# A change to a kernel

A Trainium2 kernel in raw Bass. Each change is traced through the code before it is run; then its result is given, and at the end why.

## The inputs

From the reference program:

~~~python
D_MODEL = 1024
BATCH = 1
SEQ = 256
DEPTH = 2
N_MIXERS = 2
N_A = (DEPTH + 1) // 2
N_B = DEPTH // 2
CHUNK = 128
A_WIDTH = D_MODEL
A_GROUPS = 8
A_GROUP_DIM = A_WIDTH // A_GROUPS
N_HEADS = 8
HEAD_DIM = D_MODEL // N_HEADS // 2
V_HEAD_DIM = 2 * HEAD_DIM
QK_WIDTH = N_HEADS * 2 * HEAD_DIM
V_WIDTH = N_HEADS * V_HEAD_DIM
Q_BLOCK = 128
ROT_DIM = HEAD_DIM // 4
ROPE_THETA = 500000.0
D_FF = 4 * D_MODEL
PLE_DIM = 256
MAX_POS_OFFSET = 4096
RMS_EPS = 1e-6
LN_EPS = 1e-5
SUBLN_EPS = 1e-5
DEPTH_2 = 1
RET_HEADS = 4
RET_DK = 128
RET_DV = 256
RET_CHUNK = 128
SWA_HEADS = 8
SWA_KV_HEADS = 2
SWA_DH = 64
WINDOW = 128
D_FF_2 = 4 * D_MODEL
EPS = 1e-6
RET_QK = RET_HEADS * RET_DK
RET_V = RET_HEADS * RET_DV
SWA_Q = SWA_HEADS * SWA_DH
SWA_KV = SWA_KV_HEADS * SWA_DH
IN_SPLITS = (RET_QK, RET_QK, RET_V, RET_V, SWA_Q, SWA_KV, SWA_KV, D_MODEL, D_MODEL)
D_IN = sum(IN_SPLITS)
SPLIT_IDX = tuple(int(i) for i in np.cumsum(IN_SPLITS)[:-1])
_drawn_inputs = setup_inputs
def setup_inputs(seed=0):
    out = dict(first_inputs(seed))
    for name, value in second_inputs(seed + 1).items():
        if name != "x":
            out[name + "_2"] = value
    return out
def setup_inputs(seed=0):
    import zlib
    import numpy as np
    out = dict(_drawn_inputs(seed))
    spreads = {}
    factors = {'g_ple_pre': 4.175,
     'a_ln_g': 3.058,
     'a_ln_b': 7.265,
     'ple_b_gate': 8.0,
     'pre_mix_norm_2': 4.161,
     'sinks_2': 14.173,
     'post_mix_norm_2': 21.217,
     'pre_mlp_norm_2': 68.428,
     'post_mlp_norm_2': 99.488}
    for name, (base, spread) in spreads.items():
        noise = np.random.default_rng([zlib.crc32(name.encode()), seed]).standard_normal(out[name].shape)
        drawn = base * np.exp(spread * noise) if base else spread * noise
        out[name] = __import__('jax').numpy.asarray(drawn.astype(out[name].dtype))
    for name, factor in factors.items():
        out[name] = (out[name] * factor).astype(out[name].dtype)
    return out
~~~

## The kernel

This version passes the check below. Parts that the changes do not touch are left out, as marked.

~~~python
import math
from contextlib import ExitStack
import concourse.bass as bass
from concourse import mybir
F32 = mybir.dt.float32
F32R = mybir.dt.float32r
BF16 = mybir.dt.bfloat16
I32 = mybir.dt.int32
ALU = mybir.AluOpType
ACT = mybir.ActivationFunctionType
AX_X = mybir.AxisListType.X
P = 128
D = 1024
KT = D // P
TT = 2
SEQ = TT * P
TILE = 2048
RING = 4
LEAD = 3
BANK = 512
X, Y = 0, 4
GAINS = 3
T_V0, T_U0, T_OUT0, T_PROJ0, T_FFN0, T_GATE0 = 0, 4, 8, 12, 13, 45
T_Q, T_K, T_V, T_WO, T_PROJ1, T_FFN1, T_GATE1 = 49, 53, 57, 61, 65, 66, 98
T_VR, T_GR, T_QR, T_KR, T_QS, T_KVS, T_GATER, T_GATES = 102, 106, 110, 112, 114, 116, 117, 121
T_RET, T_SWA, T_OUT2, T_FFN2, T_END = 125, 129, 131, 135, 167
FFN_TILES = (T_FFN0, T_FFN1, T_FFN2)
FFN_CHUNKS = 8
C_PRE = {0: 0, 1: 9, 2: 13, 3: 18, 4: 26, 5: 30, 6: 34, 7: 48}
C_Y0, C_O1, C_SWA, C_RET, C_MERGED = 5, 22, (38, 43), 39, 44
C_P = {0: 4, 1: 17}
(A_V0, A_OUT0, A_PROJ0, A_FFN0, A_GATE0, A_Q, A_K, A_WO, A_PROJ1, A_FFN1, A_GATE1,
 A_VR, A_GR, A_GATER, A_GATES, A_YS, A_OUT2, A_FFN2) = range(18)
# ... lines 34 to 36 left out
GAIN_PRE = (G_PRE0, G_FPRE0, G_PPRE0, G_PRE1, G_FPRE1, G_PPRE1, G_PRE2, G_FPRE2)
GAIN_POST = (G_POST0, G_FPOST0, G_PPOST0, G_POST1, G_FPOST1, G_PPOST1, G_POST2, G_FPOST2)
def rms_order():
    order = []
    for j in range(9):
        for t in range(2):
            order += [("post", j, t)] * (j >= 1) + [("pre", j, t)] * (j <= 7)
    return {key: n for n, key in enumerate(order)}
RMS = rms_order()
SSQ = {key: n + 1 + sum(k[0] == "pre" for k in list(RMS)[:n + 1]) for key, n in RMS.items()}
HEADS = 8
ROT = 16
LAMBDA_INIT = 0.8 - 0.6 * math.exp(-0.3)
RET_HEADS, RET_DV = 4, 256
SWA_HEADS, SWA_DH = 8, 64
SLOPES = [2.0 ** (-8.0 / SWA_HEADS * (h + 1)) for h in range(SWA_HEADS)]
RMS_EPS, LN_EPS, SUBLN_EPS, RET_EPS = 1e-6, 1e-5, 1e-5, 1e-6
ROUND_MAGIC = 1.5 * 2.0 ** 23
TWO_PI_PARTS = (6.28125, 0.0019350051879882812, 3.0199159819567e-07)
K_ID, K_DIST, K_CAUSAL, K_DECAY, K_TRIU, K_FREQ, K_END = 0, 128, 512, 640, 1664, 1792, 1800
def build(nc, a, out):
    ctx = ExitStack()
    with ctx:
        def sb(name, shape, dt=F32):
            return ctx.enter_context(nc.sbuf_tensor(name, shape, dt))
        def sem(name):
            return ctx.enter_context(nc.semaphore(name))
# ... lines 64 to 73 left out
        scratch = sb("scratch", [P, 1536])
        xn = sb("xn", [P, TT, D])
        junk = sb("junk", [P, 2, D], BF16)
        gain = sb("gain", [P, GAINS, D])
# ... lines 78 to 80 left out
        ms = sb("ms", [P, 2, len(RMS)])
        rstd = sb("rstd", [P, len(RMS)])
# ... lines 83 to 94 left out
        trig_arg = sb("trig_arg", [P, 2, 2, 8])
        trig_n = sb("trig_n", [P, 2, 8])
        trig = sb("trig", [P, 2, 2, 8])
        ps = ctx.enter_context(nc.psum_tensor("ps", [P, 8, BANK], F32))
        relu = scratch[:, 0:1024].rearrange("p (b c) -> p b c", b=2)
        squared = scratch[:, 1024:1536]
        ident = cst[:, K_ID:K_ID + P]
        def flat(x):
            return x.rearrange("p a c -> p (a c)")
        def pair(x, t):
            return x[:, t, :].rearrange("p (b c) -> p b c", b=2)
        def half_of(x, t, b):
            return x[:, t, b * BANK:b * BANK + BANK]
        def h_halves(j, t, b):
            return 4 * (j - 1) + 2 * t + b + 1
        def acc_pair(acc, t):
            return ps[:, acc + 2 * t:acc + 2 * t + 2, :]
        def bank4(b):
            return ps[:, b, :].rearrange("p (k c) -> p k c", k=4)
        def act_part(x, t, b):
            return x[:, 4 * b:4 * b + 4, t * P:t * P + P]
        def xn_bank(b):
            return flat(xn[:, :, :])[:, b * BANK:b * BANK + BANK]
        def repeat(x, n):
            return x.unsqueeze(1).broadcast_to([P, n, x.shape[1]])
        v0 = arena[:, 0:2048].rearrange("p (t c) -> p t c", t=TT)
        proj = arena[:, 0:2048].rearrange("p (t c) -> p t c", t=TT)
# ... lines 122 to 136 left out
        sig_r = arena[:, 0:2048].rearrange("p (t c) -> p t c", t=TT)
        sig_s = arena[:, 2048:4096].rearrange("p (t c) -> p t c", t=TT)
# ... lines 139 to 173 left out
        def rows_out(w, c0, n):
            return [w[:, c:c + 256].rearrange("(k p) c -> p k c", p=P) for c in range(c0, c0 + n, 256)]
        def split_high(act, T, lap=0):
# ... lines 177 to 180 left out
        def split_low(dve, T, lap=0):
# ... lines 182 to 192 left out
            def load_all(T, tiles):
                for n, src in enumerate(tiles):
                    load(T + n, src)
# ... lines 196 to 201 left out
                def dyn(v, n):
                    return v[bass.ds(n, 1)].rearrange("o p k q -> (o p) k q")
# ... lines 204 to 249 left out
        def _(pool):
# ... lines 251 to 260 left out
            def load_gain(n):
                if n >= GAINS:
                    pool.wait_ge(*freed[n - GAINS])
                pool.dma_start(gain[:, n % GAINS, :], gains[n].broadcast_to([P, D])).then_inc(
                    gain_loaded[n % GAINS], 16)
            def load_p(layer):
                pool.dma_start(ptok[:, :, :], a["p"][layer, 0].rearrange("(t p) c -> p t c", p=P)).then_inc(
                    p_loaded, 16)
            added = [0]
            def to_dev(dst, with_eps, src, eps, scale=1.0):
                added[0] += 1
                pool.tensor_scalar(with_eps, src, scale, eps, ALU.mult, ALU.add).then_inc(eps_added, 1)
                pool.wait_ge(eps_added, added[0])
                return pool.tensor_tensor(dst, with_eps, minus_half[:, 0:src.shape[1]], ALU.pow)
            def rms(j, t):
                for kind in (("post",) if j >= 1 else ()) + (("pre",) if j <= 7 else ()):
                    n = RMS[kind, j, t]
                    pool.wait_ge(ssq_made, SSQ[kind, j, t])
                    src = ms[:, 0, n:n + 1]
                    if kind == "pre":
                        pool.tensor_tensor(src, src, ms[:, 1, n:n + 1], ALU.add).then_inc(halves_added, 1)
                        pool.wait_ge(halves_added, 2 * j + t + 1)
                    to_dev(rstd[:, n:n + 1], ms[:, 1, n:n + 1], src, RMS_EPS).then_inc(rstd_made, 1)
            load_gain(0)
            load_p(0)
            pool.dma_start(cst[:, P:], a["consts"][:, P:]).then_inc(const_loaded, 16)
            pool.dma_start(ws_raw, a["a_w_s"][0].rearrange("g t s -> t g s")).then_inc(ws_loaded, 16)
            pool.dma_start(bs, a["a_b_s"].rearrange("a g t -> a (g t)").broadcast_to([P, D])
                           .rearrange("p (g c) -> p g c", g=8)).then_inc(ws_loaded, 16)
            pool.memset(minus_half[:, :], -0.5).then_inc(consts_set, 1)
            pool.wait_ge(consts_set, 1)
            for t in range(TT):
                rms(0, t)
            for n, name in enumerate(("b_lam_q1", "b_lam_q2", "b_lam_k1", "b_lam_k2")):
                pool.dma_start(vecs[:, 64 * n:64 * n + 64], a[name].broadcast_to([P, 64])).then_inc(vec_loaded, 16)
            pool.dma_start(vecs[:, 256:384], a["b_subln_g"].broadcast_to([P, P])).then_inc(vec_loaded, 16)
            pool.dma_start(vecs[:, 384:392], a["sinks_2"].broadcast_to([P, 8])).then_inc(vec_loaded, 16)
            pool.dma_start(pos_i[:, :], a["positions"].rearrange("a (t p) -> p (a t)", p=P),
                           allow_slow_non_contiguous=True).then_inc(vec_loaded, 16)
            load_gain(1)
            load_gain(2)
            pool.wait_ge(pt_made, 1)
            load_p(1)
            for t in range(TT):
                pool.wait_ge(v_var, t + 1)
                to_dev(dev[:, t:t + 1], mv_eps[:, t:t + 1], mv[:, t, 1:2], LN_EPS).then_inc(v_dev, 1)
            load_gain(3)
# ... lines 308 to 352 left out
        def _(act):
            split = [0]
            def splits_through(T):
                while split[0] <= min(T, T_END - 1):
                    split_high(act, split[0])
                    split[0] += 1
            def convert(step, src, dst, made, value):
                act.wait_ge(made, value)
                act.copy(dst, src).then_inc(acth_made, 1)
            def convert_transposed(first, acc, made, value):
                for t in range(TT):
                    for b in range(2):
                        convert(first + 2 * t + b, bank4(acc + 2 * t + b), act_part(acth, t, b),
                                made, value + 2 * t + b + 1)
            def wait_product(n, T, t):
                if t == 0:
                    act.wait_ge(acc_done, n + 1)
                else:
                    act.wait_ge(tile_used, T + 1)
            def squares_post(j, t, src):
                n = RMS["post", j, t]
                if n >= 2:
                    act.wait_ge(ssq_made, SSQ["post", j, t] - 2)
                act.activation(pair(junk, n % 2), src, ACT.Square, scale=1 / 32,
                               accum_out=ms[:, 0, n:n + 1]).then_inc(ssq_made, 1)
            def squares_pre(j, t):
                n = RMS["pre", j, t]
                for b in range(2):
                    if j >= 1:
                        act.wait_ge(h_made, h_halves(j, t, b))
                    if n >= 1:
                        act.wait_ge(ssq_made, SSQ["pre", j, t] - 2 + b)
                    act.activation(half_of(junk, n % 2, b), half_of(h, t, b), ACT.Square, scale=1 / 32,
                                   accum_out=ms[:, b, n:n + 1]).then_inc(ssq_made, 1)
            def boundary(j, T, ready=None, beside=True):
                for t in range(TT):
                    if j >= 1:
                        ready(t)
                        squares_post(j, t, acc_pair(Y, t))
                    else:
                        act.wait_ge(x_loaded[t], 16)
                    splits_through(T + 2 * t)
                    squares_pre(j, t)
                    splits_through(T + 1 + t + (t and beside))
                    for b in range(2):
                        convert(C_PRE[j] + 2 * t + b, bank4(Y + 2 * t + b), act_part(acth, t, b),
                                xt_made, 4 * j + 2 * t + b + 1)
                splits_through(T + 3)
            def product_ready(n, T):
                return lambda t: wait_product(n, T, t)
            def hidden(T, half, n, lap=0):
                act.wait_ge(tile_used, T + 1 + 4 * lap)
                if not isinstance(n, int) or n >= 2:
                    act.wait_ge(hidl_made, n - 1)
                act.activation(relu[:, half, :], ps[:, X + half, :], ACT.Relu).then_inc(relu_made, 1)
                act.wait_ge(relu_made, n + 1)
                act.activation(hidh[:, half, :], relu[:, half, :], ACT.Square).then_inc(hidh_made, 1)
            def projection(layer, product, T):
                for t in range(TT):
                    wait_product(product, T, t)
                    act.copy(pair(proj, t), acc_pair(X, t)).then_inc(proj_made, 1)
            def ffn(f):
                T, n = FFN_TILES[f], 16 * f
                splits_through(T + 3)
                hidden(T, 0, n)
                splits_through(T + 4)
                hidden(T + 1, 1, n + 1)
                splits_through(T + 5)
                def chunk(lap, last=False):
                    split_high(act, T + 6, lap)
                    hidden(T + 3, 0, n + 2 + 2 * lap, lap)
                    split_high(act, T + 7, lap)
                    if not last:
                        split_high(act, T + 8, lap)
                    hidden(T + 5, 1, n + 3 + 2 * lap, lap)
                    if not last:
                        split_high(act, T + 9, lap)
                last = f == 2
                with act.Fori(0, FFN_CHUNKS - 1 - last) as lap:
                    chunk(lap)
                if last:
                    chunk(FFN_CHUNKS - 2, True)
                split[0] = T + 34
            def sigmoids(layer, t):
                act.wait_ge(gate_in, 2 * layer + t + 1)
                act.activation(xn[:, t, :], xn[:, t, :], ACT.Sigmoid).then_inc(gate_out, 1)
            def gated_boundary(j, T, layer):
                for t in range(TT):
                    sigmoids(layer, t)
                    splits_through(T)
                    act.wait_ge(e_made, 2 * layer + t + 1)
                    squares_post(j, t, pair(xn, t))
                    splits_through(T + 1 + t)
                    squares_pre(j, t)
                    if t == 1:
                        splits_through(T + 3)
                    for b in range(2):
                        convert(C_PRE[j] + 2 * t + b, bank4(Y + 2 * t + b), act_part(acth, t, b),
                                xt_made, 4 * j + 2 * t + b + 1)
            boundary(0, T_V0)
            convert(C_P[0], ps[:, Y, :], flat(ph), pt_made, 1)
            act.wait_ge(trig_in, 1)
            act.activation(trig[:, :, :, :], trig_arg[:, :, :, :], ACT.Sin).then_inc(trig_out, 1)
            act.wait_ge(lam_in, 1)
            act.activation(lam[:, 130:132], lam[:, 128:130], ACT.Exp).then_inc(lam_out, 1)
            for t in range(TT):
                wait_product(A_V0, T_V0 + 3, t)
                act.activation(pair(v0, t), acc_pair(X, t), ACT.Gelu_apprx_tanh).then_inc(v_gelu, 1)
                splits_through(T_U0 + (2, 3)[t])
            for j in range(4):
                act.wait_ge(tile_used, T_U0 + j + 1)
                act.activation(ut[:, j, :], ps[:, Y + j, :], ACT.Gelu_apprx_tanh).then_inc(u_gelu, 1)
                splits_through(T_U0 + j + LEAD + 1)
                for b in range(4 if j == 3 else 0):
                    convert(C_Y0 + b, xn_bank(b), flat(acth[:, 2 * b:2 * b + 2, :]), y_made, b + 1)
            boundary(1, T_PROJ0, product_ready(A_OUT0, T_OUT0 + 3), beside=False)
            projection(0, A_PROJ0, T_PROJ0)
            ffn(0)
            boundary(2, T_GATE0, product_ready(A_FFN0, T_FFN0 + 31))
            convert(C_P[1], ps[:, X + 2, :], flat(ph), pt_made, 2)
            splits_through(T_GATE0 + 3)
            gated_boundary(3, T_Q, 0)
            splits_through(T_Q + 3)
            for t in range(TT):
                wait_product(A_Q, T_Q + 3, t)
                act.copy(pair(qtok, t), acc_pair(Y, t)).then_inc(q_copied, 1)
                splits_through(T_K + (2, 3)[t])
            for t in range(TT):
                wait_product(A_K, T_K + 3, t)
                act.copy(pair(xn, t), acc_pair(X, t)).then_inc(k_copied, 1)
                splits_through(T_V + (2, 3)[t])
            for b in range(4):
                act.wait_ge(kt_psum, b + 1)
                act.copy(flat(kt_[:, 2 * b:2 * b + 2, :]), ps[:, X + b, :]).then_inc(kt_made, 1)
            def copy_v(n):
                act.wait_ge(tile_used, T_V + 2 * n + 2)
                act.copy(v1[:, :, n * BANK:n * BANK + BANK], ps[:, Y:Y + 2, :]).then_inc(v_copied, 1)
            copy_v(0)
            def exponentials(i):
# ... lines 492 to 504 left out
            def copy_attnt(i):
                act.wait_ge(attnt_psum, i + 1)
                if i >= 2:
                    act.wait_ge(o_psum, i - 1)
                act.copy(attnt[:, i % 2, :], ps[:, Y + 2 + i % 2, 0:384]).then_inc(attnt_made, 1)
            def copy_o(i):
                act.wait_ge(o_psum, i + 1)
                for t in range(TT):
                    last = act.activation(junk[:, t, P * i:P * i + P], ps[:, Y + 2 + i % 2, P * t:P * t + P],
                                          ACT.Square, accum_out=o_ms[:, 0, i, t:t + 1])
                last.then_inc(o_var, 1)
                act.copy(o1[:, :, P * i:P * i + P],
                         ps[:, Y + 2 + i % 2, 0:256].rearrange("p (t c) -> p t c", t=2)).then_inc(o_copied, 1)
            def convert_o(half):
                for t in range(TT):
                    n = 2 * half + t
                    convert(C_O1 + n, bank4((X if half else Y) + t), act_part(acth, t, half), o_trans, n + 1)
            for i in range(HEADS + 2):
# ... lines 523 to 526 left out
                if 1 <= i <= HEADS:
                    copy_attnt(i - 1)
                if i == HEADS + 1:
                    convert_o(0)
                if i >= 2:
                    copy_o(i - 2)
                if i >= 3:
                    splits_through(min(T_WO + i - 3, T_WO + 3))
            convert_o(1)
            boundary(4, T_PROJ1, product_ready(A_WO, T_WO + 3), beside=False)
            projection(1, A_PROJ1, T_PROJ1)
            ffn(1)
            boundary(5, T_GATE1, product_ready(A_FFN1, T_FFN1 + 31))
            splits_through(T_GATE1 + 3)
            gated_boundary(6, T_VR, 1)
            splits_through(T_VR + 3)
            for t in range(TT):
                wait_product(A_VR, T_VR + 3, t)
                act.copy(pair(vr, t), acc_pair(Y, t)).then_inc(vr_made, 1)
                splits_through(T_GR + (2, 3)[t])
            for t in range(TT):
                wait_product(A_GR, T_GR + 3, t)
                act.activation(pair(xn, t), acc_pair(X, t), ACT.Silu).then_inc(silu_made, 1)
                splits_through(T_QR + (2, 3)[t])
            for j in range(4):
                act.wait_ge(tile_used, T_QR + j + 1)
                dst = qrt if j < 2 else krt
                act.copy(flat(dst[:, 2 * (j % 2):2 * (j % 2) + 2, :]), ps[:, Y + j, :]).then_inc(qrt_made, 1)
                splits_through(T_QR + j + 1 + LEAD)
            for j in range(2):
                act.wait_ge(tile_used, T_QS + j + 1)
                act.copy(flat(qst[:, 2 * j:2 * j + 2, :]), ps[:, Y + j, :]).then_inc(qs_made, 1)
                splits_through(T_QS + j + 1 + LEAD)
            act.wait_ge(tile_used, T_KVS + 1)
            act.copy(flat(kvt), ps[:, Y + 2, :]).then_inc(kv_made, 1)
            def window_exp(i):
                s = i % 2
                act.wait_ge(win_in, i + 1)
                for blk, (lo, hi) in enumerate(((0, 128), (128, 384))):
                    act.activation(win[:, s, lo:hi], win[:, s, lo:hi], ACT.Exp, bias=soft[:, s, 2 + blk:3 + blk],
                                   scale=0.125, accum_out=soft[:, s, 4 + blk:5 + blk])
                act.activation(soft[:, s, 6:8], soft[:, s, 2:4], ACT.Exp,
                               bias=vecs[:, 384 + i:385 + i]).then_inc(win_exp, 1)
            def copy_wint(i):
                act.wait_ge(wint_psum, i + 1)
                if i >= 2:
                    act.wait_ge(wo_psum, i - 1)
                act.copy(wint[:, i % 2, :], ps[:, Y + 2, 0:384]).then_inc(wint_made, 1)
            for i in range(SWA_HEADS + 2):
                if i < SWA_HEADS:
                    splits_through(T_GATER + i + LEAD)
                if i == 0:
                    act.wait_ge(vs_psum, 1)
                    act.copy(flat(vs), ps[:, Y + 3, 0:256]).then_inc(vs_made, 1)
                if i == 3:
                    for t in range(TT):
                        wait_product(A_GATER, T_GATER + 3, t)
                        act.activation(pair(sig_r, t), acc_pair(X, t), ACT.Sigmoid).then_inc(sigr_made, 1)
                if i == 7:
                    for t in range(TT):
                        wait_product(A_GATES, T_GATES + 3, t)
                        act.activation(pair(sig_s, t), acc_pair(X, t), ACT.Sigmoid).then_inc(sigs_made, 1)
                if i < SWA_HEADS:
                    window_exp(i)
                if i == 8:
                    convert_transposed(C_RET, X, ret_trans, 0)
                if i >= 2:
                    copy_wint(i - 2)
# ... lines 595 to 597 left out
            convert(C_SWA[1], ps[:, Y + 3, :], hidh[:, 1, :], wo_psum, 8)
            splits_through(T_OUT2)
            for t in range(TT):
                for b in range(2):
                    convert(C_MERGED + 2 * t + b, bank4(X + 2 * t + b), act_part(acth, t, b), merged_trans,
                            2 * t + b + 1)
                splits_through(T_OUT2 + (2, 3)[t])
            boundary(7, T_FFN2, product_ready(A_OUT2, T_OUT2 + 3), beside=False)
            ffn(2)
            for t in range(TT):
                wait_product(A_FFN2, T_FFN2 + 31, t)
                squares_post(8, t, acc_pair(Y, t))
        @block.vector
        def _(dve):
            split = [0]
            chain = [0]
            def splits_through(T):
                while split[0] <= min(T, T_END - 1):
                    split_low(dve, split[0])
                    split[0] += 1
            def link(ins):
                chain[0] += 1
                ins.then_inc(dve_chain, 1)
                dve.wait_ge(dve_chain, chain[0])
            def gained(n):
                dve.wait_ge(gain_loaded[n % GAINS], 16 * (n // GAINS + 1))
            def convert(step, src, high_part, low_part):
                dve.wait_ge(acth_made, step + 1)
                dve.tensor_tensor(low_part, src, high_part.bitcast(F32), ALU.subtract).then_inc(actl_made, 1)
            def convert_transposed(first, acc):
                for t in range(TT):
                    for b in range(2):
                        convert(first + 2 * t + b, bank4(acc + 2 * t + b), act_part(acth, t, b),
                                act_part(actl, t, b))
            def add_to_h(j, t, from_psum=True):
                g = GAIN_POST[j - 1]
                gained(g)
                n = RMS["post", j, t]
                dve.wait_ge(rstd_made, n + 1)
                for b in range(2):
                    src = ps[:, Y + 2 * t + b, :] if from_psum else half_of(xn, t, b)
                    chain[0] += 1
                    dve.scalar_tensor_tensor(half_of(xn, t, b), src, rstd[:, n:n + 1], half_of(gain, g % GAINS, b),
                                             ALU.mult, ALU.mult).then_inc(dve_chain, 1)
                for b in range(2):
                    dve.wait_ge(dve_chain, chain[0] - 1 + b)
                    dve.tensor_tensor(half_of(h, t, b), half_of(h, t, b), half_of(xn, t, b), ALU.add).then_inc(
                        h_made, 1)
            def norm_h(j, t):
                g = GAIN_PRE[j]
                gained(g)
                n = RMS["pre", j, t]
                if j >= 1:
                    dve.wait_ge(h_made, h_halves(j, t, 1))
                dve.wait_ge(rstd_made, n + 1)
                for b in range(2):
                    dve.scalar_tensor_tensor(half_of(xn, t, b), half_of(h, t, b), rstd[:, n:n + 1],
                                             half_of(gain, g % GAINS, b), ALU.mult, ALU.mult).then_inc(xn_made, 1)
            def convert_tile(first, acc, t):
                for b in range(2):
                    convert(first + 2 * t + b, bank4(acc + 2 * t + b), act_part(acth, t, b), act_part(actl, t, b))
            def boundary(j, T, beside=True):
                for t in range(TT):
                    if j >= 1:
                        add_to_h(j, t)
                    splits_through(T + 2 * t)
                    norm_h(j, t)
                    splits_through(T + 1 + t + (t and beside))
                    convert_tile(C_PRE[j], Y, t)
                splits_through(T + 3)
            def gated_boundary(j, T, layer, product, last_tile, bias):
                gained(bias)
                for t in range(TT):
                    if t == 0:
                        dve.wait_ge(acc_done, product + 1)
                    else:
                        dve.wait_ge(tile_used, last_tile + 1)
                    dve.tensor_tensor(pair(xn, t), acc_pair(Y, t), pair(gain, bias % GAINS), ALU.add).then_inc(
                        gate_in, 1)
                    dve.wait_ge(gate_out, 2 * layer + t + 1)
                    dve.wait_ge(proj_made, 2 * layer + t + 1)
                    dve.tensor_tensor(xn[:, t, :], xn[:, t, :], proj[:, t, :], ALU.mult).then_inc(e_made, 1)
                    splits_through(T)
                    add_to_h(j, t, from_psum=False)
                    splits_through(T + 1 + t)
                    norm_h(j, t)
                    splits_through(T + 1 + 2 * t)
                    convert_tile(C_PRE[j], Y, t)
            def hidden(half, n):
                dve.wait_ge(relu_made, n + 1)
                if not isinstance(n, int) or n >= 1:
                    dve.wait_ge(hidl_made, n)
                dve.tensor_tensor(squared, relu[:, half, :], relu[:, half, :], ALU.mult).then_inc(squared_made, 1)
                dve.wait_ge(squared_made, n + 1)
                dve.wait_ge(hidh_made, n + 1)
                dve.tensor_tensor(hidl[:, half, :], squared, hidh[:, half, :].bitcast(F32),
                                  ALU.subtract).then_inc(hidl_made, 1)
            def ffn(f):
                T, n = FFN_TILES[f], 16 * f
                splits_through(T + 3)
                hidden(0, n)
                splits_through(T + 4)
                hidden(1, n + 1)
                splits_through(T + 5)
                def chunk(lap, last=False):
                    split_low(dve, T + 6, lap)
                    hidden(0, n + 2 + 2 * lap)
                    split_low(dve, T + 7, lap)
                    if not last:
                        split_low(dve, T + 8, lap)
                    hidden(1, n + 3 + 2 * lap)
                    if not last:
                        split_low(dve, T + 9, lap)
                last = f == 2
                with dve.Fori(0, FFN_CHUNKS - 1 - last) as lap:
                    chunk(lap)
                if last:
                    chunk(FFN_CHUNKS - 2, True)
                split[0] = T + 34
# ... lines 717 to 835 left out
            def combine(i):
                s = i % 2
                dve.wait_ge(prob_made, i + 1)
                if i >= 2:
                    dve.wait_ge(attnt_psum, i - 1)
                link(dve.reciprocal(soft[:, s, 12:16], soft[:, s, 8:12]))
                link(dve.tensor_scalar(soft[:, s, 13:16:2], soft[:, s, 13:16:2], lam[:, 133:134], None, ALU.mult))
                for blk, (lo, hi) in enumerate(((0, 128), (128, 384))):
                    last = dve.tensor_scalar(prob[:, s, 1, lo:hi], prob[:, s, 1, lo:hi],
                                             soft[:, s, 13 + 2 * blk:14 + 2 * blk], None, ALU.mult)
                link(last)
                for blk, (lo, hi) in enumerate(((0, 128), (128, 384))):
                    last = dve.scalar_tensor_tensor(attn[:, s, lo:hi], prob[:, s, 0, lo:hi],
                                                    soft[:, s, 12 + 2 * blk:13 + 2 * blk], prob[:, s, 1, lo:hi],
                                                    ALU.mult, ALU.add)
                last.then_inc(attn_made, 1)
            def norm_o(i):
                dve.wait_ge(o_dev, i + 1)
                dve.wait_ge(o_copied, i + 1)
                for t in range(TT):
                    o_head = o1[:, t, P * i:P * i + P]
                    last = dve.scalar_tensor_tensor(o_head, o_head, o_ms[:, 2, i, t:t + 1], vecs[:, 256:384],
                                                    ALU.mult, ALU.mult)
                last.then_inc(o_normed, 1)
            def convert_o(half):
                for t in range(TT):
                    convert(C_O1 + 2 * half + t, bank4((X if half else Y) + t), act_part(acth, t, half),
                            act_part(actl, t, half))
            maxima(0)
            for i in range(HEADS):
                if i + 1 < HEADS:
                    maxima(i + 1)
                combine(i)
                if i >= 3:
                    norm_o(i - 3)
                    splits_through(min(T_WO + i - 3, T_WO + 3))
            norm_o(5)
            norm_o(6)
            convert_o(0)
            norm_o(7)
            convert_o(1)
            boundary(4, T_PROJ1, beside=False)
# ... lines 878 to 947 left out
            for t in range(TT):
                dve.wait_ge(sigr_made, 2)
                dve.wait_ge(sigs_made, 2)
                if t == 0:
                    dve.wait_ge(acc_done, A_YS + 1)
                else:
                    dve.wait_ge(tile_used, T_SWA + 2)
                dve.tensor_tensor(pair(xn, t), pair(sig_r, t), acc_pair(X, t), ALU.mult)
                link(dve.tensor_tensor(pair(sig_s, t), pair(sig_s, t), acc_pair(Y, t), ALU.mult))
                dve.tensor_tensor(xn[:, t, :], xn[:, t, :], sig_s[:, t, :], ALU.add).then_inc(merged_made, 1)
                convert_tile(C_MERGED, X, t)
                splits_through(T_OUT2 + (2, 3)[t])
            boundary(7, T_FFN2, beside=False)
            ffn(2)
            for t in range(TT):
                add_to_h(8, t)
        @block.tensor
        def _(pe):
            def half_product(T, t, oph, opl, k0, acc, start=False, stop=False, signal=False, lap=0):
                pe.wait_ge(low_made, T + 1 + 4 * lap)
                wh = high[:, T % RING, :].rearrange("p (k c) -> p k c", k=2)
# ... lines 969 to 977 left out
                if t == 1:
                    last.then_inc(tile_used, 1)
                elif signal:
                    last.then_inc(acc_done, 1)
            def product(T, oph, opl, k0, acc, start=False, stop=False, signal=False, lap=0):
                for t in range(TT):
                    half_product(T, t, oph, opl, k0, acc, start, stop, signal, lap)
            def run(T, count, t, acc, oph=acth, opl=actl, lo=0, hi=None, signal=True, ready=None):
                for j in range(lo, count if hi is None else hi):
                    if ready:
                        pe.wait_ge(actl_made, ready + j + 1)
                    half_product(T + j, t, oph, opl, 2 * j, acc, start=(j == 0), stop=(j == count - 1),
                                 signal=(signal and j == count - 1))
# ... lines 991 to 1001 left out
            def transpose_tile(tok, acc, t, ready, value, made, halves=False):
                for b in range(2):
                    pe.wait_ge(ready, value - (1 - b if halves else 0))
                    for k in range(4):
                        f = (4 * b + k) * P
                        last = pe.transpose(ps[:, acc + 2 * t + b, k * P:k * P + P], tok[:, t, f:f + P], ident)
                    last.then_inc(made, 1)
            def turn(j, t):
                transpose_tile(xn, Y, t, xn_made, 4 * j + 2 * t + 2, xt_made, halves=True)
            def converted(first, t):
                pe.wait_ge(actl_made, first + 2 * t + 2)
# ... lines 1013 to 1023 left out
            def hid(x, half):
                return x[:, half, :].rearrange("p (k c) -> p k c", k=2)
# ... lines 1026 to 1028 left out
            def ffn(f):
                T, n = FFN_TILES[f], 16 * f
                if f < 2:
                    pe.wait_ge(proj_made, 2 * f + 1)
                up(T, 0, n)
                up(T + 1, 1, n + 1)
                down(T + 2, 0, n, start=True)
                with pe.Fori(0, FFN_CHUNKS - 2) as lap:
                    up(T + 3, 0, n + 2 + 2 * lap, lap)
                    down(T + 4, 1, n + 1 + 2 * lap, lap=lap)
                    up(T + 5, 1, n + 3 + 2 * lap, lap)
                    down(T + 6, 0, n + 2 + 2 * lap, lap=lap)
                up(T + 27, 0, n + 14)
                down(T + 28, 1, n + 13)
                up(T + 29, 1, n + 15)
                for t in range(TT):
                    for half in range(2):
                        pe.wait_ge(hidl_made, n + 15 + half)
                        half_product(T + 30 + half, t, hid(hidh, half), hid(hidl, half), 0, Y, stop=half == 1,
                                     signal=half == 1)
            def turn_p(layer, bank):
                pe.wait_ge(p_loaded, 16 * (layer + 1))
                for k in range(2):
                    for t in range(TT):
                        last = pe.transpose(ps[:, bank, 256 * k + P * t:256 * k + P * t + P],
                                            ptok[:, t, P * k:P * k + P], ident)
                last.then_inc(pt_made, 1)
            def to_ffn(j, layer, T):
                if layer is not None:
                    pe.wait_ge(actl_made, C_P[layer] + 1)
                    for t in range(TT):
                        run(T, 1, t, X, ph, pl)
                turn(j, 1)
                converted(C_PRE[j], 1)
            pe.wait_ge(ident_loaded, 16)
            turn(0, 0)
            converted(C_PRE[0], 0)
            run(T_V0, 4, 0, X, hi=1)
            turn(0, 1)
            run(T_V0, 4, 0, X, lo=1, hi=2)
            turn_p(0, Y)
            pe.wait_ge(ws_loaded, 32)
            for g in range(8):
                last = pe.transpose(ps[:, X + 2 + g // 4, (g % 4) * P:(g % 4) * P + P], ws_raw[:, g, :], ident)
                if g % 4 == 3:
                    last.then_inc(wst_psum, 1)
# ... lines 1075 to 1271 left out
            run(T_RET, 4, 1, X, signal=False, hi=3)
            swah = hidh[:, :, :].rearrange("p b (k c) -> p (b k) c", k=2)
            swal = hidl[:, :, :].rearrange("p b (k c) -> p (b k) c", k=2)
            pe.wait_ge(actl_made, C_SWA[1] + 1)
            run(T_SWA, 2, 0, Y, swah, swal)
            run(T_RET, 4, 1, X, signal=False, lo=3)
            run(T_SWA, 2, 1, Y, swah, swal)
            transpose_tile(xn, X, 0, merged_made, 1, merged_trans)
            converted(C_MERGED, 0)
            run(T_OUT2, 4, 0, Y, hi=3)
            transpose_tile(xn, X, 1, merged_made, 2, merged_trans)
            run(T_OUT2, 4, 0, Y, lo=3)
            converted(C_MERGED, 1)
            run(T_OUT2, 4, 1, Y, hi=3)
            turn(7, 0)
# ... lines 1287 to 1296 left out
    before = np.where(i + P - j < P, i + P - j, far)
# ... lines 1298 to 1308 left out
def kernel(**inputs):
# ... lines 1310 to 1314 left out
    for name, value in {**inputs, "consts": constants()}.items():
        v = np.ascontiguousarray(value)
        arrays[f"in_{name}"] = v
        args[name] = nc.dram_tensor(f"in_{name}", v.shape, mybir.dt.from_np(v.dtype), kind="ExternalInput").ap()
    out = nc.dram_tensor("out_h", (1, SEQ, D), F32, kind="ExternalOutput").ap()
# ... lines 1320 to 1323 left out
~~~

## The check

Each version is built for the chip and then run in the instruction-level simulator with its race detector on. The run must end, and the outputs must be finite and agree with the reference within bounds. A version can fail by a data race, a semaphore race, a deadlock, NaN or inf, wrong values, a read of memory that it has not written, or a refusal by the build. The simulator fills memory that was never written with NaN and refuses most reads of bytes that still belong to an earlier tile.

## Change 1, to the kernel above

~~~diff
--- before.py
+++ after.py
@@ -43,7 +43,6 @@
             order += [("post", j, t)] * (j >= 1) + [("pre", j, t)] * (j <= 7)
     return {key: n for n, key in enumerate(order)}
 RMS = rms_order()
-SSQ = {key: n + 1 + sum(k[0] == "pre" for k in list(RMS)[:n + 1]) for key, n in RMS.items()}
 HEADS = 8
 ROT = 16
 LAMBDA_INIT = 0.8 - 0.6 * math.exp(-0.3)
@@ -98,6 +97,7 @@
         ps = ctx.enter_context(nc.psum_tensor("ps", [P, 8, BANK], F32))
         relu = scratch[:, 0:1024].rearrange("p (b c) -> p b c", b=2)
         squared = scratch[:, 1024:1536]
+        weighed = scratch[:, 0:1024].rearrange("p (b c) -> p b c", b=2)
         ident = cst[:, K_ID:K_ID + P]
         def flat(x):
             return x.rearrange("p a c -> p (a c)")
@@ -275,11 +275,10 @@
             def rms(j, t):
                 for kind in (("post",) if j >= 1 else ()) + (("pre",) if j <= 7 else ()):
                     n = RMS[kind, j, t]
-                    pool.wait_ge(ssq_made, SSQ[kind, j, t])
+                    pool.wait_ge(ssq_made, 2 * n + 2)
                     src = ms[:, 0, n:n + 1]
-                    if kind == "pre":
-                        pool.tensor_tensor(src, src, ms[:, 1, n:n + 1], ALU.add).then_inc(halves_added, 1)
-                        pool.wait_ge(halves_added, 2 * j + t + 1)
+                    pool.tensor_tensor(src, src, ms[:, 1, n:n + 1], ALU.add).then_inc(halves_added, 1)
+                    pool.wait_ge(halves_added, n + 1)
                     to_dev(rstd[:, n:n + 1], ms[:, 1, n:n + 1], src, RMS_EPS).then_inc(rstd_made, 1)
             load_gain(0)
             load_p(0)
@@ -369,31 +368,36 @@
                     act.wait_ge(acc_done, n + 1)
                 else:
                     act.wait_ge(tile_used, T + 1)
-            def squares_post(j, t, src):
-                n = RMS["post", j, t]
+            def square_sum(kind, j, t, b, src):
+                n = RMS[kind, j, t]
                 if n >= 2:
-                    act.wait_ge(ssq_made, SSQ["post", j, t] - 2)
-                act.activation(pair(junk, n % 2), src, ACT.Square, scale=1 / 32,
-                               accum_out=ms[:, 0, n:n + 1]).then_inc(ssq_made, 1)
+                    act.wait_ge(ssq_made, 2 * n + b - 3)
+                act.activation(half_of(junk, n % 2, b), src, ACT.Square, scale=1 / 32,
+                               accum_out=ms[:, b, n:n + 1]).then_inc(ssq_made, 1)
+            def squares_post(j, t, in_psum=True):
+                for b in range(2):
+                    square_sum("post", j, t, b, ps[:, Y + 2 * t + b, :] if in_psum else half_of(xn, t, b))
             def squares_pre(j, t):
-                n = RMS["pre", j, t]
                 for b in range(2):
                     if j >= 1:
                         act.wait_ge(h_made, h_halves(j, t, b))
-                    if n >= 1:
-                        act.wait_ge(ssq_made, SSQ["pre", j, t] - 2 + b)
-                    act.activation(half_of(junk, n % 2, b), half_of(h, t, b), ACT.Square, scale=1 / 32,
-                                   accum_out=ms[:, b, n:n + 1]).then_inc(ssq_made, 1)
-            def boundary(j, T, ready=None, beside=True):
+                    square_sum("pre", j, t, b, half_of(h, t, b))
+            def boundary(j, T, ready=None, beside=True, between=None):
                 for t in range(TT):
                     if j >= 1:
                         ready(t)
-                        squares_post(j, t, acc_pair(Y, t))
+                        squares_post(j, t)
                     else:
                         act.wait_ge(x_loaded[t], 16)
-                    splits_through(T + 2 * t)
+                    if j >= 1:
+                        splits_through(T + 2 * t)
                     squares_pre(j, t)
-                    splits_through(T + 1 + t + (t and beside))
+                    if j == 0:
+                        splits_through(T + 2 * t)
+                    else:
+                        splits_through(T + 1 + t + (t and beside))
+                    if t and between:
+                        between()
                     for b in range(2):
                         convert(C_PRE[j] + 2 * t + b, bank4(Y + 2 * t + b), act_part(acth, t, b),
                                 xt_made, 4 * j + 2 * t + b + 1)
@@ -407,10 +411,12 @@
                 act.activation(relu[:, half, :], ps[:, X + half, :], ACT.Relu).then_inc(relu_made, 1)
                 act.wait_ge(relu_made, n + 1)
                 act.activation(hidh[:, half, :], relu[:, half, :], ACT.Square).then_inc(hidh_made, 1)
-            def projection(layer, product, T):
-                for t in range(TT):
-                    wait_product(product, T, t)
-                    act.copy(pair(proj, t), acc_pair(X, t)).then_inc(proj_made, 1)
+            def projection(product, T):
+                def copies():
+                    for t in range(TT):
+                        wait_product(product, T, t)
+                        act.copy(pair(proj, t), acc_pair(X, t)).then_inc(proj_made, 1)
+                return copies
             def ffn(f):
                 T, n = FFN_TILES[f], 16 * f
                 splits_through(T + 3)
@@ -437,18 +443,19 @@
                 act.wait_ge(gate_in, 2 * layer + t + 1)
                 act.activation(xn[:, t, :], xn[:, t, :], ACT.Sigmoid).then_inc(gate_out, 1)
             def gated_boundary(j, T, layer):
-                for t in range(TT):
-                    sigmoids(layer, t)
-                    splits_through(T)
+                sigmoids(layer, 0)
+                for t in range(TT):
                     act.wait_ge(e_made, 2 * layer + t + 1)
-                    squares_post(j, t, pair(xn, t))
-                    splits_through(T + 1 + t)
+                    squares_post(j, t, in_psum=False)
+                    splits_through(T + 1 + 2 * t)
                     squares_pre(j, t)
-                    if t == 1:
-                        splits_through(T + 3)
+                    splits_through(T + 2 + t)
                     for b in range(2):
                         convert(C_PRE[j] + 2 * t + b, bank4(Y + 2 * t + b), act_part(acth, t, b),
                                 xt_made, 4 * j + 2 * t + b + 1)
+                    if t == 0:
+                        sigmoids(layer, 1)
+                        splits_through(T + 3)
             boundary(0, T_V0)
             convert(C_P[0], ps[:, Y, :], flat(ph), pt_made, 1)
             act.wait_ge(trig_in, 1)
@@ -465,8 +472,8 @@
                 splits_through(T_U0 + j + LEAD + 1)
                 for b in range(4 if j == 3 else 0):
                     convert(C_Y0 + b, xn_bank(b), flat(acth[:, 2 * b:2 * b + 2, :]), y_made, b + 1)
-            boundary(1, T_PROJ0, product_ready(A_OUT0, T_OUT0 + 3), beside=False)
-            projection(0, A_PROJ0, T_PROJ0)
+            boundary(1, T_PROJ0, product_ready(A_OUT0, T_OUT0 + 3), beside=False,
+                     between=projection(A_PROJ0, T_PROJ0))
             ffn(0)
             boundary(2, T_GATE0, product_ready(A_FFN0, T_FFN0 + 31))
             convert(C_P[1], ps[:, X + 2, :], flat(ph), pt_made, 2)
@@ -530,11 +537,10 @@
                     convert_o(0)
                 if i >= 2:
                     copy_o(i - 2)
-                if i >= 3:
-                    splits_through(min(T_WO + i - 3, T_WO + 3))
+                splits_through(T_WO + min(max(i - 1, i < 2 and i), 3))
             convert_o(1)
-            boundary(4, T_PROJ1, product_ready(A_WO, T_WO + 3), beside=False)
-            projection(1, A_PROJ1, T_PROJ1)
+            boundary(4, T_PROJ1, product_ready(A_WO, T_WO + 3), beside=False,
+                     between=projection(A_PROJ1, T_PROJ1))
             ffn(1)
             boundary(5, T_GATE1, product_ready(A_FFN1, T_FFN1 + 31))
             splits_through(T_GATE1 + 3)
@@ -572,20 +578,23 @@
                 if i >= 2:
                     act.wait_ge(wo_psum, i - 1)
                 act.copy(wint[:, i % 2, :], ps[:, Y + 2, 0:384]).then_inc(wint_made, 1)
+            def gate_sigmoid(product, T, t, dst, made):
+                wait_product(product, T, t)
+                act.activation(pair(dst, t), acc_pair(X, t), ACT.Sigmoid).then_inc(made, 1)
             for i in range(SWA_HEADS + 2):
+                if i == 3:
+                    gate_sigmoid(A_GATER, T_GATER + 3, 0, sig_r, sigr_made)
+                if i == 7:
+                    gate_sigmoid(A_GATES, T_GATES + 3, 0, sig_s, sigs_made)
                 if i < SWA_HEADS:
                     splits_through(T_GATER + i + LEAD)
                 if i == 0:
                     act.wait_ge(vs_psum, 1)
                     act.copy(flat(vs), ps[:, Y + 3, 0:256]).then_inc(vs_made, 1)
                 if i == 3:
-                    for t in range(TT):
-                        wait_product(A_GATER, T_GATER + 3, t)
-                        act.activation(pair(sig_r, t), acc_pair(X, t), ACT.Sigmoid).then_inc(sigr_made, 1)
+                    gate_sigmoid(A_GATER, T_GATER + 3, 1, sig_r, sigr_made)
                 if i == 7:
-                    for t in range(TT):
-                        wait_product(A_GATES, T_GATES + 3, t)
-                        act.activation(pair(sig_s, t), acc_pair(X, t), ACT.Sigmoid).then_inc(sigs_made, 1)
+                    gate_sigmoid(A_GATES, T_GATES + 3, 1, sig_s, sigs_made)
                 if i < SWA_HEADS:
                     window_exp(i)
                 if i == 8:
@@ -601,12 +610,12 @@
                 for b in range(2):
                     convert(C_MERGED + 2 * t + b, bank4(X + 2 * t + b), act_part(acth, t, b), merged_trans,
                             2 * t + b + 1)
-                splits_through(T_OUT2 + (2, 3)[t])
+                splits_through(T_OUT2 + 3)
             boundary(7, T_FFN2, product_ready(A_OUT2, T_OUT2 + 3), beside=False)
             ffn(2)
             for t in range(TT):
                 wait_product(A_FFN2, T_FFN2 + 31, t)
-                squares_post(8, t, acc_pair(Y, t))
+                squares_post(8, t)
         @block.vector
         def _(dve):
             split = [0]
@@ -629,20 +638,24 @@
                     for b in range(2):
                         convert(first + 2 * t + b, bank4(acc + 2 * t + b), act_part(acth, t, b),
                                 act_part(actl, t, b))
-            def add_to_h(j, t, from_psum=True):
+            def add_to_h(j, t, in_psum=True):
                 g = GAIN_POST[j - 1]
                 gained(g)
                 n = RMS["post", j, t]
+                for b in range(2):
+                    src = ps[:, Y + 2 * t + b, :] if in_psum else half_of(xn, t, b)
+                    chain[0] += 1
+                    if t:
+                        dve.wait_ge(h_made, h_halves(j, 0, b))
+                    if in_psum:
+                        dve.wait_ge(ssq_made, 2 * n + b + 1)
+                    dve.tensor_tensor(weighed[:, b, :], src, half_of(gain, g % GAINS, b), ALU.mult).then_inc(
+                        dve_chain, 1)
                 dve.wait_ge(rstd_made, n + 1)
                 for b in range(2):
-                    src = ps[:, Y + 2 * t + b, :] if from_psum else half_of(xn, t, b)
-                    chain[0] += 1
-                    dve.scalar_tensor_tensor(half_of(xn, t, b), src, rstd[:, n:n + 1], half_of(gain, g % GAINS, b),
-                                             ALU.mult, ALU.mult).then_inc(dve_chain, 1)
-                for b in range(2):
                     dve.wait_ge(dve_chain, chain[0] - 1 + b)
-                    dve.tensor_tensor(half_of(h, t, b), half_of(h, t, b), half_of(xn, t, b), ALU.add).then_inc(
-                        h_made, 1)
+                    dve.scalar_tensor_tensor(half_of(h, t, b), weighed[:, b, :], rstd[:, n:n + 1], half_of(h, t, b),
+                                             ALU.mult, ALU.add).then_inc(h_made, 1)
             def norm_h(j, t):
                 g = GAIN_PRE[j]
                 gained(g)
@@ -658,8 +671,7 @@
                     convert(first + 2 * t + b, bank4(acc + 2 * t + b), act_part(acth, t, b), act_part(actl, t, b))
             def boundary(j, T, beside=True):
                 for t in range(TT):
-                    if j >= 1:
-                        add_to_h(j, t)
+                    add_to_h(j, t)
                     splits_through(T + 2 * t)
                     norm_h(j, t)
                     splits_through(T + 1 + t + (t and beside))
@@ -667,22 +679,25 @@
                 splits_through(T + 3)
             def gated_boundary(j, T, layer, product, last_tile, bias):
                 gained(bias)
-                for t in range(TT):
-                    if t == 0:
-                        dve.wait_ge(acc_done, product + 1)
-                    else:
-                        dve.wait_ge(tile_used, last_tile + 1)
+                def biased(t):
+                    dve.wait_ge(*((tile_used, last_tile + 1) if t else (acc_done, product + 1)))
                     dve.tensor_tensor(pair(xn, t), acc_pair(Y, t), pair(gain, bias % GAINS), ALU.add).then_inc(
                         gate_in, 1)
+                biased(0)
+                for t in range(TT):
                     dve.wait_ge(gate_out, 2 * layer + t + 1)
                     dve.wait_ge(proj_made, 2 * layer + t + 1)
                     dve.tensor_tensor(xn[:, t, :], xn[:, t, :], proj[:, t, :], ALU.mult).then_inc(e_made, 1)
-                    splits_through(T)
-                    add_to_h(j, t, from_psum=False)
-                    splits_through(T + 1 + t)
+                    dve.wait_ge(e_made, 2 * layer + t + 1)
+                    add_to_h(j, t, in_psum=False)
+                    splits_through(T + 3 * t)
                     norm_h(j, t)
-                    splits_through(T + 1 + 2 * t)
+                    if t == 0:
+                        biased(1)
                     convert_tile(C_PRE[j], Y, t)
+                    if t == 0:
+                        splits_through(T + 2)
+                splits_through(T + 3)
             def hidden(half, n):
                 dve.wait_ge(relu_made, n + 1)
                 if not isinstance(n, int) or n >= 1:
@@ -868,7 +883,7 @@
                 combine(i)
                 if i >= 3:
                     norm_o(i - 3)
-                    splits_through(min(T_WO + i - 3, T_WO + 3))
+                splits_through(T_WO + min(max(i - 1, i < 2 and i), 3))
             norm_o(5)
             norm_o(6)
             convert_o(0)
@@ -955,8 +970,9 @@
                 dve.tensor_tensor(pair(xn, t), pair(sig_r, t), acc_pair(X, t), ALU.mult)
                 link(dve.tensor_tensor(pair(sig_s, t), pair(sig_s, t), acc_pair(Y, t), ALU.mult))
                 dve.tensor_tensor(xn[:, t, :], xn[:, t, :], sig_s[:, t, :], ALU.add).then_inc(merged_made, 1)
+                splits_through(T_OUT2 + 3 * t)
                 convert_tile(C_MERGED, X, t)
-                splits_through(T_OUT2 + (2, 3)[t])
+                splits_through(T_OUT2 + 2)
             boundary(7, T_FFN2, beside=False)
             ffn(2)
             for t in range(TT):
@@ -1063,9 +1079,8 @@
             pe.wait_ge(ident_loaded, 16)
             turn(0, 0)
             converted(C_PRE[0], 0)
-            run(T_V0, 4, 0, X, hi=1)
+            run(T_V0, 4, 0, X, hi=2)
             turn(0, 1)
-            run(T_V0, 4, 0, X, lo=1, hi=2)
             turn_p(0, Y)
             pe.wait_ge(ws_loaded, 32)
             for g in range(8):
@@ -1275,8 +1290,9 @@
             pe.wait_ge(actl_made, C_SWA[1] + 1)
             run(T_SWA, 2, 0, Y, swah, swal)
             run(T_RET, 4, 1, X, signal=False, lo=3)
-            run(T_SWA, 2, 1, Y, swah, swal)
+            run(T_SWA, 2, 1, Y, swah, swal, hi=1)
             transpose_tile(xn, X, 0, merged_made, 1, merged_trans)
+            run(T_SWA, 2, 1, Y, swah, swal, lo=1)
             converted(C_MERGED, 0)
             run(T_OUT2, 4, 0, Y, hi=3)
             transpose_tile(xn, X, 1, merged_made, 2, merged_trans)
~~~

### Trace

1. The hunks in order.
   - `SSQ` goes.
   - `weighed` is a new view of `scratch[:, 0:1024]`, the same bytes as `relu`.
   - Pool `rms` waits on `ssq_made` 2n+2 and adds the two `ms` halves for every kind (`halves_added` n+1).
   - ACT: squares go by halves through `square_sum`. `boundary` gets new split places for j = 0 and a `between` hook. `projection` becomes that hook. `gated_boundary` is reordered. WO splits come earlier, gate sigmoids of t=0 move ahead of splits, and OUT2 splits come earlier.
   - DVE: `add_to_h` weighs into `weighed` before the rstd wait. `boundary` loses `if j >= 1`. `gated_boundary` moves `biased(1)` ahead. WO and OUT2 splits move.
   - PE: V0 tile 1 runs before `turn(0, 1)`. SWA tile 1 of t=1 runs after the first merged transpose.

2. Counts of `ssq_made`. Each n now gives two increments, so half b of n is number 2n+b+1. First n=0: 1, 2. A middle one, `("post",1,0)`, is n=2: 5, 6. The last is n=31 (16 pre + 16 post): 63, 64. Pool waits 2n+2, which is the second half. Among the square sums, junk slot n%2, half b, was last written by n-2 as increment 2(n-2)+b+1 = 2n+b-3, exactly `act.wait_ge(ssq_made, 2 * n + b - 3)`. Only ACT increments in the printed lines. These counts agree.

3. Pool. `halves_added` rises once per `rms` item; the order post, pre per (j,t) is the order of `RMS`, so n+1 is right. `ms[:, 1, n]` is read by the add, the add is waited for, then `to_dev` overwrites it. All of this is SBUF, legal for Pool.

4. Does `weighed` overwrite live `relu`? At boundary 2, t=0, DVE first waits `ssq_made` 2n+b+1. ACT issues that square after `acc_done` of the FFN, whose PE products waited `hidl_made` n+15+half. `hidl_made` follows both reads of relu (`squared_made`, `hidh_made`). So the relu bytes are dead. In the other direction, the first relu of the next FFN waits `tile_used`, thus the up product, thus converts, thus `norm_h`'s h_made wait, which covers the last reads of `weighed`.

5. Reuse of `weighed` between t=0 and t=1. `dve.wait_ge(h_made, h_halves(j, 0, b))` is 4(j-1)+b+1, the completion of the read of that half. Between boundaries, `norm_h(j,1)` waits `h_halves(j,1,1)` = 4j, so all earlier reads are done. The gated case has no ssq wait but follows boundary 2 or 5 the same way. RAW: `chain[0]` rises twice, and waits chain-1 and chain come before each use.

6. PSUM collision: ACT squares bank Y+2t+b, DVE multiplies from that bank. The Trainium skill's PSUM page says ACT and DVE on one bank and quadrant collide, reads included. DVE waits for half b to complete; while ACT squares half 1, DVE reads the bank of half 0. Different banks. The gated source is SBUF.

7. The new STT takes `weighed` and `h` from SBUF with a [P,1] rstd, output h. Gain is still read before h_made. Legal and ordered; the value (y·gain)·rstd + h is the same up to rounding.

8. Removed guard: `boundary(0, ...)` on DVE would evaluate `RMS["post", 0, t]`, which has no key. Is it called? `norm_h` keeps `if j >= 1`, so `norm_h(0, t)` is called from somewhere, but the DVE start lies in the left-out lines 717 to 835. Printed DVE calls are 4 and 7. This cannot be decided from printed lines; it remains a risk.

9. ACT start. t=0: squares, split 0, convert after PE's `turn(0, 0)`. t=1: squares, splits to 2, then convert. PE's `run(T_V0, 4, 0, X, hi=2)` needs splits 0 and 1. ACT's split 1 depends on `x_loaded[1]` and on tile 0's converts, never on `turn(0, 1)`. No cycle.

10. `between`. ACT at t=1 waits for PROJ before converting t=1. In `to_ffn` PE runs the projection before `turn(j, 1)`, and tile T_PROJ is split at t=0. No cycle. `proj` is in `arena`; the wait on the finished OUT0 or WO product precedes this write, so older mixer data has been consumed. PE's `proj_made` 2f+1 still guards X and X+1.

11. Gated boundary, T=49. ACT t=0: sigmoid 0, e_made, squares, splits to 50, pre squares, split 51, convert. A ring of 4 makes 50 need tile 46 and 51 need 47. The earlier code also needed 50 before the pre squares; 51 comes after them, so it no longer holds back `turn(3, 0)`. DVE's `biased(1)` waits for tile 48's t=1 product before converting t=0. If PE left that product behind `converted(.., 0)` there would be a cycle, but those PE lines are left out. In the printed merge section, PE finishes the outstanding t=1 product before `converted`.
   `biased(1)` writes `xn[:, 1]` and reads Y+2, Y+3; `turn(3, 0)` uses `xn[:, 0]` and Y, Y+1. Disjoint. ACT `sigmoids(layer, 1)` follows its t=0 converts and DVE waits gate_out only after its own, so the pair progresses.

12. WO splits: i=0 gives +0, i=1 gives +1, i=2 gives +1, i=3 gives +2, i=4 gives +3, then 3. +0 and +1 need T_V and T_V+1 used, which `copy_v(0)` waits for (T_V+2). +2 and +3 need the second V half, placed in left-out lines. On DVE, i=1 waits for ACT's end of i=1, which needs attnt 0, produced from combine(0): done already.

13. Gates in the window loop. At i=3, `acc_done` of GATER needs tile +3, split at i=0. At i=7, GATES needs tile +7, split at i=4. Neither needs the split that now follows. Sigmoid t=0 reads X, X+1 while t=1 writes X+2, X+3.

14. Merge. ACT's split 134 at t=0 needs tile 130 used; PE runs SWA `lo=1` right after the first transpose, before `converted(C_MERGED, 0)`. DVE's wait `tile_used` 131 is met the same way. DVE splits 131 before converting t=0, then 132 and 133, then 134 before converting t=1; PE uses 131 to 133, transposes t=1, then 134. The transpose hits X and X+1, the open group Y+2 and Y+3, so its `has_written` bits are left alone.

15. Every printed wait closes. The riskiest new access is `weighed` over `relu` and the Y bank read before rstd, closed by `dve.wait_ge(ssq_made, 2 * n + b + 1)`. What is left are the unseen DVE prologue and unseen PE order around the gates and V. A pass is the forecast.

Verdict before the run: it passes the check (chance of passing: 73 in 100).

### Result

The version passed the check.

## Why change 1 passed

A near version failed with a data race:

~~~text
RaceCondition: Single-core race (core 0)
WRITE(scratch) without proper synchronization with prior op READ(scratch) which is DVE instruction #694, but this WRITE is only synchronized with DVE instructions through #693.
Prior Instruction I-2880 : DVE TensorScalarPtr wait:S[dve_chain]>=134 out=[dt.float32@h_set:[[2048, 128], [1, 512]]] in=[dt.float32@scratch_set:[[1536, 128], [1, 512]], dt.float32@rstd_set+30:[[32, 128], [1, 1]], dt.float32@h_set:[[2048, 128], [1, 512]]] op0=AluOpType.mult reverse0=False op1=AluOpType.add reverse1=False apply_transpose=False is_tensor_scalar_addr=False is_scalar_tensor_tensor=True is_tensor_tensor_scan=False negate_second_output=False  update:S[h_made]++1
[cut]
~~~

From that version to this one:

~~~diff
--- before.py
+++ after.py
@@ -646,4 +646,6 @@
                     src = ps[:, Y + 2 * t + b, :] if in_psum else half_of(xn, t, b)
                     chain[0] += 1
+                    if t:
+                        dve.wait_ge(h_made, h_halves(j, 0, b))
                     if in_psum:
                         dve.wait_ge(ssq_made, 2 * n + b + 1)
~~~

The change could most easily have broken at the reuse of `weighed` in `add_to_h`. The old code kept each t's product in its own `half_of(xn, t, b)`. The new code gives t=0 and t=1 the same bytes, `weighed[:, b, :]`. The multiply of t=1 may overwrite them only after the t=0 `scalar_tensor_tensor` has read them, and `dve.wait_ge(h_made, h_halves(j, 0, b))` waits for that instruction's own increment.

For j from 1 to 7, `norm_h(j, 0)` comes between the two and already waits `h_halves(j, 0, 1)`. At j=8 the tail is only `add_to_h(8, t)`, with no `norm_h`.

The near version lacks exactly these two lines, and its message lands there. `rstd_set+30` is n=30, the key `("post", 8, 0)`. The unshifted scratch and `h` operands are half 0. The pending read is therefore the t=0, b=0 update, I-2880. The cut message does not print the write; it is likely the t=1, b=0 multiply. The added wait for that half is 4·7+0+0+1 = 29, which I-2880's `h_made` increment supplies.

The deciding rule: a DVE write over bytes that an earlier DVE instruction reads needs a wait covering that read or an explicit drain between them, and issue order does not count.

The trace in hindsight. The forecast was right. Step 5 decided it: it quoted the `h_made` wait and its value. It did not say that for j up to 7 `norm_h(j, 0)` covers the reuse anyway, so that the line matters at j=8. Step 15 ranked the `ssq_made` wait as the riskiest closure, while the near version failed on the `h_made` one.

One wording in step 11 is false: it says that split 51 "no longer holds back `turn(3, 0)`". The old ACT code reached split 51 only at t=1, through `splits_through(T + 1 + t)`, after its t=0 squares and converts, so it did not hold back that turn before either. In the new order split 51 follows the t=0 pre squares, so it does not hold back that turn either. The other steps hold.

Steps 8, 11 and 12 rested partly on left-out lines. The pass settles that DVE does not reach `add_to_h(0, ...)` while building, that `biased(1)` before `convert_tile` makes no cycle with PE, and that the earlier WO splits do not deadlock. It settles these for the simulator; a chip was not run.

To carry over. When a change replaces per-t temporaries with one shared buffer, check that the second writer waits for the first reader's completion at every call site, especially a last call without the instruction that waited in between.
